# A change to a kernel

A Trainium2 kernel in Tile. Each change is traced through the code before it is run; then its result is given, and at the end why.

## The inputs

From the reference program:

~~~python
D_MODEL = 1024
BATCH = 1
SEQ = 256
DEPTH = 1
HEAD_DIM = 64
FOX_HEADS = 8
NSA_HEADS = 8
NSA_KV_GROUPS = 2
NSA_HPG = NSA_HEADS // NSA_KV_GROUPS
FOX_WIDTH = FOX_HEADS * HEAD_DIM
NSA_WIDTH = NSA_HEADS * HEAD_DIM
NSA_KV_WIDTH = NSA_KV_GROUPS * HEAD_DIM
CMP_BLOCK = 32
CMP_STRIDE = 16
SEL_BLOCK = 64
SEL_TOPN = 16
WINDOW = 512
FOX_Q_BLOCK = 128
NSA_Q_BLOCK = 64
REL_BUCKETS = 32
REL_MAX_DIST = 128
N_EXPERTS = 32
TOP_K = 4
D_EXPERT = D_MODEL
SWIGLU_LIMIT = 7.0
SWIGLU_ALPHA = 1.702
MOE_BLOCK = 256
RMS_EPS = 1e-6
NEG = -1e30
BIG = 1e9
IN_SIZES = (FOX_WIDTH, FOX_WIDTH, FOX_WIDTH, FOX_HEADS, NSA_WIDTH,
            NSA_KV_WIDTH, NSA_KV_WIDTH, NSA_KV_WIDTH, NSA_KV_WIDTH, NSA_KV_WIDTH, NSA_KV_WIDTH,
            3 * NSA_HEADS, D_MODEL, D_MODEL)
IN_WIDTH = sum(IN_SIZES)
kernel_name = "hybrid_fox_nsa_moe_block"
_drawn_inputs = setup_inputs
def setup_inputs(seed: int = 0) -> dict:
    key = jax.random.key(seed)
    ks = jax.random.split(key, 32)
    f32 = jnp.float32
    L, D, E, F = DEPTH, D_MODEL, N_EXPERTS, D_EXPERT
    def nrm(k, shape, s):
        return jax.random.normal(k, shape, f32) * s
    return {
        "x": nrm(ks[0], (BATCH, SEQ, D), 1.0),
        "c": nrm(ks[1], (BATCH, D), 1.0),
        "w_ada": nrm(ks[2], (L, D, 6 * D), 0.5 * D ** -0.5),
        "b_ada": nrm(ks[3], (L, 6 * D), 0.02),
        "g_mix_pre": 1.0 + nrm(ks[4], (L, D), 0.05),
        "g_mix_post": 1.0 + nrm(ks[5], (L, D), 0.05),
        "w_in": nrm(ks[6], (L, D, IN_WIDTH), D ** -0.5),
        "b_forget": jax.random.uniform(ks[7], (L, FOX_HEADS), f32, 3.0, 6.0),
        "pe_k": nrm(ks[8], (L, CMP_BLOCK, HEAD_DIM), 0.5),
        "pe_v": nrm(ks[9], (L, CMP_BLOCK, HEAD_DIM), 0.5),
        "w_cmp_k": nrm(ks[10], (L, CMP_BLOCK * HEAD_DIM, HEAD_DIM), (CMP_BLOCK * HEAD_DIM) ** -0.5),
        "w_cmp_v": nrm(ks[11], (L, CMP_BLOCK * HEAD_DIM, HEAD_DIM), (CMP_BLOCK * HEAD_DIM) ** -0.5),
        "w_fox_proj": nrm(ks[12], (L, FOX_WIDTH, D), FOX_WIDTH ** -0.5),
        "w_nsa_proj": nrm(ks[13], (L, NSA_WIDTH, D), NSA_WIDTH ** -0.5),
        "w_mix_out": nrm(ks[14], (L, D, D), D ** -0.5),
        "rel_bias": nrm(ks[15], (REL_BUCKETS, NSA_HEADS), 0.5),
        "g_ffn_pre": 1.0 + nrm(ks[16], (L, D), 0.05),
        "g_ffn_post": 1.0 + nrm(ks[17], (L, D), 0.05),
        "w_router": nrm(ks[18], (L, D, E), D ** -0.5),
        "b_router": nrm(ks[19], (L, E), 0.01),
        "w_gate": nrm(ks[20], (L, E, D, F), D ** -0.5),
        "b_gate": nrm(ks[21], (L, E, F), 0.01),
        "w_up": nrm(ks[22], (L, E, D, F), D ** -0.5),
        "b_up": nrm(ks[23], (L, E, F), 0.01),
        "w_down": nrm(ks[24], (L, E, F, D), F ** -0.5),
        "b_down": nrm(ks[25], (L, E, D), 0.01),
    }
def setup_inputs(seed=0):
    import zlib
    import numpy as np
    out = dict(_drawn_inputs(seed))
    spreads = {}
    factors = {'pe_k': 8.0,
     'g_ffn_post': 4.176,
     'b_router': 3.065,
     'b_gate': 8.0,
     'b_up': 8.0,
     'b_down': 8.0}
    for name, (base, spread) in spreads.items():
        noise = np.random.default_rng([zlib.crc32(name.encode()), seed]).standard_normal(out[name].shape)
        drawn = base * np.exp(spread * noise) if base else spread * noise
        out[name] = __import__('jax').numpy.asarray(drawn.astype(out[name].dtype))
    for name, factor in factors.items():
        out[name] = (out[name] * factor).astype(out[name].dtype)
    return out
~~~

## The kernel

This version passes the check below. Parts that the changes do not touch are left out, as marked.

~~~python
import math
from contextlib import ExitStack
import numpy as np
import concourse.bass as bass
import concourse.tile as tile
from concourse import mybir
from concourse._compat import with_exitstack
F32 = mybir.dt.float32
F32R = mybir.dt.float32r
BF = mybir.dt.bfloat16
I32 = mybir.dt.int32
U32 = mybir.dt.uint32
AF = mybir.ActivationFunctionType
OP = mybir.AluOpType
AX = mybir.AxisListType
ET = mybir.EngineType
S, D = 256, 1024
KT = D // 128
NE, TOPK = 32, 4
NBUCKET, MAXDIST = 32, 128
NEG = -1e30
EPS = 1e-6
LIMIT, ALPHA = 7.0, 1.702
CH = 64
C_ID, C_IOTA, C_SLOT, C_ES, C_QM, C_NP = 0, 128, 256, 259, 291, 297
C_U, C_CM, C_BD, C_RV, C_HS, C_FL, C_NF = 0, 128, 384, 392, 394, 402, 530
P_C, P_BADA, P_GPRE, P_GPOST, P_GFPRE, P_GFPOST, P_PEK, P_PEV, P_BF, P_BR, P_N = (
# ... lines 28 to 58 left out
def block_kernel(ctx: ExitStack, tc: tile.TileContext, consts_d, buck_d, params_d, relb_d, x_d, xT_d, wada_d, win_d,
                 wc_d, wfox_d, wnsa_d, wmix_d, wr_d, bias_d, wg_d, wu_d, wd_d, out_d):
    nc = tc.nc
    PS = bass.MemoryType.PSUM
    pers = ctx.enter_context(tc.tile_pool(name="pers", bufs=1, side="left"))
    pz = ctx.enter_context(tc.tile_pool(name="two", bufs=1, side="left"))
    A_BUFS, B_BUFS, C_BUFS, SPLITS = 7, 5, 3, 3
    poolA = ctx.enter_context(tc.tile_pool(name="strA", bufs=A_BUFS, side="left"))
    ring = [(poolA, "wa")] * A_BUFS
    ring_pos = [0]
    def stream(src, cut=False):
        pool, tag = ring[ring_pos[0] % len(ring)]
        ring_pos[0] += 1
        t = pool.tile([128, 2048], F32, name=tag, tag=tag, **({"bufs": SPLITS} if tag == "sp" else {}))
        n, cols = src.shape[1], src.shape[2]
        v = t[:, :n * cols].rearrange("p (a b) -> p a b", a=n)
        if cut:
            nc.sync.dma_start(v[:, :n // 2, :], src[:, :n // 2, :])
            nc.sync.dma_start(v[:, n // 2:, :], src[:, n // 2:, :])
        else:
            nc.sync.dma_start(v, src)
        return v
    frA = ctx.enter_context(ExitStack())
    fa = frA.enter_context(tc.tile_pool(name="frA", bufs=1, side="right"))
    frC = ctx.enter_context(ExitStack())
    fc = frC.enter_context(tc.tile_pool(name="frC", bufs=1, side="right"))
    frB = ctx.enter_context(ExitStack())
    fb = frB.enter_context(tc.tile_pool(name="frB", bufs=1, side="right"))
    frP = ctx.enter_context(ExitStack())
    pp = frP.enter_context(tc.tile_pool(name="psF", bufs=1, space=PS))
    par = pers.tile([128, P_N], F32, name="par")
    nc.sync.dma_start(par, params_d)
    cst = pers.tile([128, C_NP], F32, name="cst")
    nc.sync.dma_start(cst, consts_d[:, :C_NP])
    xt = pers.tile([128, 2, D], F32, name="xt")
    nc.sync.dma_start(xt, x_d.rearrange("(i p) d -> p i d", p=128))
    ident = cst[:, C_ID:C_ID + 128]
    iota1 = cst[:, C_IOTA:C_IOTA + 128]
    def load_ada(v, qs=range(4)):
        src = wada_d.rearrange("(n p) k -> p n k", p=128)
        for q in qs:
            ada_w[v, q] = stream(src[:, 8 * v + 2 * q:8 * v + 2 * q + 2, :])
    ada_w = {}
    buck = fb.tile([32, 768], F32, name="buck", tag="L3p", bufs=2)
    nc.sync.dma_start(buck, buck_d)
    relb = fb.tile([32, 8], F32, name="relb")
# ... lines 105 to 112 left out
    cstF = fa.tile([128, C_NF], F32, name="cstF")
    ucum = cstF[:, C_U:C_U + 128]
    def ps_pj(name="pj"):
        return pp.tile([128, 512], F32, name=name, tag="pj", bufs=2)
    def ps_s(name="sS"):
        return pp.tile([128, 2, 512], F32, name=name, tag="sS", bufs=2)
    def ps_t(name="pT"):
        return pp.tile([128, 512], F32, name=name, tag="pT", bufs=1)
    def ps_o(name="pO"):
        return pp.tile([128, 512], F32, name=name, tag="pO", bufs=1)
    small = pers
    def rsqrt(v, name):
        w = pers.tile([128, 4], F32, name=name)
        wi = w.bitcast(I32)
        nc.vector.tensor_scalar(w[:, 0:1], v[:, 0:1], 1.0 / D, EPS, op0=OP.mult, op1=OP.add)
        nc.vector.scalar_tensor_tensor(w[:, 0:1], v[:, 1:2], 1.0 / D, w[:, 0:1], op0=OP.mult, op1=OP.add)
        nc.vector.tensor_scalar(wi[:, 1:2], wi[:, 0:1], 1, None, op0=OP.arith_shift_right)
        nc.vector.tensor_scalar(wi[:, 2:3], wi[:, 1:2], -1.0, float(0x5f3759df), op0=OP.mult, op1=OP.add)
        nc.vector.tensor_scalar(w[:, 0:1], w[:, 0:1], -0.5, None, op0=OP.mult)
        y, t = w[:, 2:3], w[:, 3:4]
        for _ in range(3):
            nc.vector.tensor_scalar(t, w[:, 0:1], y, y, op0=OP.mult, op1=OP.mult)
            nc.vector.tensor_scalar(y, t, 1.5, y, op0=OP.add, op1=OP.mult)
        return y
    def square_sum(src, scr, ss):
        nc.scalar.activation(scr, src, AF.Square, accum_out=ss)
    ones = fa.tile([128, 128], F32, name="ones")
    nc.gpsimd.memset(ones, 1.0)
    scol = pers.tile([128, 8], F32, name="scol")
    nc.scalar.activation(scol, par[:, P_C:P_C + 8], AF.Sigmoid)
    nc.vector.tensor_tensor(scol, par[:, P_C:P_C + 8], scol, op=OP.mult)
    cb_ = pers.tile([128, D], F32, name="cbc")
    for b in range(2):
        ps = ps_pj("cbp")
# ... lines 147 to 149 left out
    xn = fc.tile([128, 4, D], F32, name="xn", tag="mg")
    xn = [xn[:, i, :] for i in range(2)]
    ss = pers.tile([128, 2, 2], F32, name="xss")
# ... lines 153 to 160 left out
    rrev = fb.tile([8, 384], F32, name="rrev", tag="p0", bufs=2)
# ... lines 162 to 164 left out
    adaT = pers.tile([128, 48], F32, name="adaT")
    def ada(v, qs=range(4)):
        for q in qs:
            for r in range(2):
                n = 8 * v + 2 * q + r
                w = ada_w[v, q][:, r, :]
                nc.vector.tensor_tensor_reduce(out=w, in0=w, in1=cb_, scale=1.0,
                                               scalar=par[:, P_BADA + n:P_BADA + n + 1], op0=OP.mult, op1=OP.add,
                                               accum_out=adaT[:, n:n + 1])
    SH1, SC1, GA1, SH2, SC2, GA2 = (adaT[:, 8 * i:8 * i + 8] for i in range(6))
    a1 = pers.tile([128, KT], F32, name="a1")
    def win_src(c0, cols, h):
        return win_d.rearrange("(k p) c -> p k c", p=128)[:, 4 * h:4 * h + 4, c0:c0 + cols]
    BLK = [("fk", 1312, 512), ("fq", 1824, 512),
           ("fv", 2336, 512), ("mf0", 2848, 512), ("mf1", 3360, 512), ("mn0", 3872, 512), ("mn1", 4384, 512)]
    blk_w = {}
    def load_blk(i):
        nm, c0, cols = BLK[i]
        blk_w[nm] = [stream(win_src(c0, cols, h)) for h in range(2)]
# ... lines 184 to 187 left out
    biasf = pers.tile([96, D], F32, name="biasf")
    nc.sync.dma_start(biasf, bias_d)
    wr = fa.tile([128, KT, 32], F32, name="wr")
    nc.sync.dma_start(wr, wr_d.rearrange("p (k e) -> p k e", k=KT))
    hhi = pz.tile([128, KT, S], F32R, name="hhi", tag="hzh")
    hlo = pz.tile([128, KT, S], F32R, name="hlo", tag="hzl")
    def split(w, n, cols):
        t = pz.tile([128, 2, 1024], F32R, name="wsp", tag="sp", bufs=SPLITS)
        hi, lo = t[:, 0, :], t[:, 1, :]
        hv = hi[:, :n * cols].rearrange("p (a b) -> p a b", a=n)
        lv = lo[:, :n * cols].rearrange("p (a b) -> p a b", a=n)
        nc.scalar.copy(hv, w)
        nc.vector.tensor_tensor(lv, w, hv.bitcast(F32), op=OP.subtract)
        return hv, lv
    def mm_T(ps, q, hv, lv):
        for k2 in range(2):
            kt = 2 * q + k2
            for ct in range(4):
                o = ps[ct // 2][:, (ct % 2) * 256:(ct % 2 + 1) * 256]
                c = slice(ct * 128, (ct + 1) * 128)
                nc.tensor.matmul(o, hv[:, k2, c], hhi[:, kt, :], start=(kt == 0 and ct % 2 == 0), stop=False,
                                 skip_group_check=True)
                nc.tensor.matmul(o, hv[:, k2, c], hlo[:, kt, :], start=False, stop=False, skip_group_check=True)
                nc.tensor.matmul(o, lv[:, k2, c], hhi[:, kt, :], start=False, stop=(kt == KT - 1),
                                 skip_group_check=True)
    def mm_N(ps, q, hv, lv):
        cols = hv.shape[2]
        for k2 in range(2):
            kt = 2 * q + k2
            for i in range(2):
                t = slice(i * 128, (i + 1) * 128)
                nc.tensor.matmul(ps[i][:, :cols], hhi[:, kt, t], hv[:, k2, :], start=(kt == 0), stop=False)
                nc.tensor.matmul(ps[i][:, :cols], hlo[:, kt, t], hv[:, k2, :], start=False, stop=False)
                nc.tensor.matmul(ps[i][:, :cols], hhi[:, kt, t], lv[:, k2, :], start=False, stop=(kt == KT - 1))
    def pairs(ps):
        return [ps[b].rearrange("p (a t) -> p a t", a=2) for b in range(2)]
    def proj_T(ws, evac):
        ps = [ps_pj("pjT") for _ in range(2)]
        for q in range(4):
            mm_T(ps, q, *split(ws[q // 2][:, 2 * (q % 2):2 * (q % 2) + 2, :], 2, 512))
        for b, v in enumerate(pairs(ps)):
            evac(b, v)
    def proj_N(ws, evac):
        ps = [ps_pj("pjN") for _ in range(2)]
        for q in range(4):
            mm_N(ps, q, *split(ws[q // 2][:, 2 * (q % 2):2 * (q % 2) + 2, :], 2, 512))
        for i in range(2):
            evac(i, ps[i])
    ps_small = [ps_pj("pjN") for _ in range(2)]
    ps_cmp, ps_nq = [[t[:, b, :] for b in range(2)] for t in (ps_s("pjC"), ps_s("pjQ"))]
    for q in range(4):
# ... lines 239 to 248 left out
        for k2 in range(2):
            kt = 2 * q + k2
            src = pt[:, k2 * 256:(k2 + 1) * 256]
            f = fb.tile([128, S], F32, name="hf", tag="p1", bufs=2)
# ... lines 253 to 258 left out
    BT = fb.tile([128, 8, 256], F32, name="BT")
# ... lines 260 to 264 left out
    vs = fb.tile([128, 2, 128], F32, name="vs")
    vw = fb.tile([128, 2, 128], F32, name="vw")
    zf = fb.tile([128, 2, 8], F32, name="zf")
    zg = fb.tile([128, 2, 24], F32, name="zg")
    def ev_small(i, ps):
        nc.vector.tensor_copy(vs[:, i, :], ps[:, 0:128])
        nc.scalar.copy(vw[:, i, :], ps[:, 128:256])
        nc.vector.tensor_tensor(zf[:, i, :], ps[:, 256:264], par[:, P_BF:P_BF + 8], op=OP.add)
        nc.vector.tensor_copy(zg[:, i, :], ps[:, 264:288])
    for i in range(2):
        ev_small(i, ps_small[i])
    lf = fb.tile([128, 2, 8], F32, name="lf")
    nc.scalar.activation(lf, zf, AF.Abs)
    nc.scalar.activation(lf, lf, AF.Exp, scale=-1.0)
    gts = fb.tile([128, 2, 24], F32, name="gts")
# ... lines 280 to 283 left out
    lf4 = fb.tile([128, 2, 4, 32], F32, name="lf4")
# ... lines 285 to 292 left out
    cumf = fb.tile([128, S], F32, name="cumf", tag="p1", bufs=2)
    XC = fb.tile([128, S], BF, name="XC")
    xt2 = fb.tile([128, S], BF, name="xt2", tag="p1", bufs=2)
# ... lines 296 to 300 left out
    hs = pers.tile([128, 8], BF, name="hs")
    nc.vector.tensor_copy(hs, cstF[:, C_HS:C_HS + 8])
    hsn = pers.tile([128, 8], BF, name="hsn")
    nc.vector.tensor_scalar(hsn, cstF[:, C_HS:C_HS + 8], -1.0, None, op0=OP.mult)
    xpk = fb.tile([128, 16, 2, 16], F32, name="xpk", tag="p0", bufs=2)
    xpv = fb.tile([128, 16, 2, 16], F32, name="xpv", tag="p0", bufs=2)
    nc.gpsimd.memset(xpk, 0.0)
    nc.gpsimd.memset(xpv, 0.0)
    ks = fb.tile([128, S], F32, name="ks")
    kw = fb.tile([128, S], F32, name="kw")
# ... lines 311 to 326 left out
    kcb = fb.tile([128, 2, 16], F32, name="kcb")
# ... lines 328 to 334 left out
    vbd = fb.tile([128, 8, 64], F32, name="vbd")
# ... lines 336 to 343 left out
    qn = fb.tile([128, 4, S], F32, name="qn")
    def ev_scale(dst):
        def f(b, ps):
            nc.scalar.mul(dst[:, 2 * b:2 * b + 2, :], ps, 0.125)
        return f
    def ev_copy(dst):
        def f(b, ps):
            nc.vector.tensor_copy(dst[:, 2 * b:2 * b + 2, :], ps)
        return f
    for b, v in enumerate(pairs(ps_nq)):
        ev_scale(qn)(b, v)
    qf = fb.tile([128, 4, S], F32, name="qf")
    kf = fb.tile([128, 4, S], F32, name="kf")
    vf = fb.tile([128, 2, 512], F32, name="vf")
    load_blk(0)
    proj_T(blk_w["fk"], ev_copy(kf))
    cb = fb.tile([128, 2, 4, 2, 16], F32, name="cb")
# ... lines 361 to 369 left out
    lc = fb.tile([128, 16, 16], F32, name="lc")
    nc.vector.tensor_tensor(lc, psc[:, :256].rearrange("p (a c) -> p a c", c=16),
                            cb.rearrange("p i j g c -> p (i j g) c"), op=OP.add)
    mc = fb.tile([128, 16], F32, name="mc")
# ... lines 374 to 387 left out
    pcT = fb.tile([128, S], F32, name="pcT_s")
    nc.scalar.copy(pcT, ppc[:, :S])
    y_hi, y_lo = {}, {}
    for br in ("n", "f"):
        y_hi[br] = fc.tile([128, 4, S], F32R, name="yhi" + br)
        y_lo[br] = fc.tile([128, 4, S], F32R, name="ylo" + br)
    def scores(q, k, sps, extra=None):
        for i, o, n in ((1, 0, 256), (0, 256, 128)):
            for g in range(2):
                h = slice(64 * g, 64 * g + 64)
                nc.tensor.matmul(sps[:, g, o:o + n], q[h, i * 128:(i + 1) * 128], k[h, 0:n], start=(i == 1),
                                 stop=(extra is None), skip_group_check=True)
        if extra is not None:
            extra(sps)
    def softmax(sps, bias, gate):
        L = fb.tile([128, 2, 384], F32, name="L", tag="L3p", bufs=2)
        m = fb.tile([128, 2, 2], F32, name="m", tag="m", bufs=3)
        s = fb.tile([128, 2, 2], F32, name="s", tag="s", bufs=3)
# ... lines 406 to 419 left out
    def attend(L, v, ops, first, last):
# ... lines 421 to 424 left out
        p0 = fb.tile([128, 2, 256], F32, name="p0", tag="p0", bufs=2)
# ... lines 426 to 429 left out
        p1 = fb.tile([128, 2, 128], F32, name="p1", tag="p1", bufs=2)
# ... lines 431 to 437 left out
    def y_out(br, j, ops):
        nc.scalar.copy(y_hi[br][:, j, :], ops[:, :S])
        nc.vector.tensor_tensor(y_lo[br][:, j, :], ops[:, :S], y_hi[br].bitcast(F32)[:, j, :], op=OP.subtract)
    def nsa_pair(j):
        ops = ps_o("nO")
        nc.tensor.matmul(ops[:, :S], vbd[:, 2 * j:2 * j + 2, :].rearrange("p g d -> p (g d)"), pcT, start=True, stop=False,
                         skip_group_check=True)
        for b, (k, v) in enumerate(((ks, vs), (kw, vw))):
            sps = ps_s("nS")
            scores(qn[:, j, :], k, sps)
            L = softmax(sps, lambda g: BT[:, 4 * g + j, :], gj[:, :, j, :, 1 + b])
            attend(L, lambda g, kt: v[:, kt, 64 * g:64 * g + 64], ops, False, b == 1)
        y_out("n", j, ops)
    cm = cstF[:, C_CM:C_CM + 256]
    def fox_pair(j):
        def decay(sps):
            for g in range(2):
                h = 2 * j + g
                for i, o, n in ((1, 0, 256), (0, 256, 128)):
                    nc.tensor.matmul(sps[:, g, o:o + n], hsn[:, h:h + 1].to_broadcast([128, 128]), XC[:, 0:n],
                                     start=False, stop=False, skip_group_check=True)
                    nc.tensor.matmul(sps[:, g, o:o + n], XC[:, i * 128:(i + 1) * 128],
                                     hs[:, h:h + 1].to_broadcast([128, n]), start=False, stop=True,
                                     skip_group_check=True)
# ... lines 462 to 464 left out
        L = softmax(sps, lambda g: cm, None)
        attend(L, lambda g, kt: vf[:, kt, (2 * j + g) * 64:(2 * j + g + 1) * 64], ops, True, True)
        y_out("f", j, ops)
    mg = fc.tile([128, 16, S], F32, name="mg", tag="mg")
    def ev_mg(c):
        def f(b, ps):
            (nc.scalar.copy if b else nc.vector.tensor_copy)(mg[:, 4 * c + 2 * b:4 * c + 2 * b + 2, :], ps)
        return f
# ... lines 473 to 486 left out
    def ev_fv(i, ps):
        (nc.scalar.copy if i else nc.vector.tensor_copy)(vf[:, i, :], ps)
# ... lines 489 to 496 left out
    poolB = ctx.enter_context(tc.tile_pool(name="strB", bufs=B_BUFS, side="left", reuse_waits="tile"))
    ring_pos[0] = 0
    ring[:] = [(poolA, "wa")] * 6 + [(poolB, "wb")] * 2
    def rows_src(w, k0, n):
        return w.rearrange("(k p) c -> p k c", p=128)[:, k0:k0 + n, :]
# ... lines 502 to 506 left out
    zhi = pz.tile([128, KT, S], F32R, name="zhi", tag="hzh")
    zlo = pz.tile([128, KT, S], F32R, name="zlo", tag="hzl")
    gp1 = pers.tile([128, KT], F32, name="gp1")
    nc.vector.tensor_tensor(gp1, GA1, par[:, P_GPOST:P_GPOST + 8], op=OP.mult)
    a2 = pers.tile([128, KT], F32, name="a2")
    nc.vector.tensor_scalar(a2, SC2, 1.0, None, op0=OP.add)
    nc.vector.tensor_tensor(a2, a2, par[:, P_GFPRE:P_GFPRE + 8], op=OP.mult)
    G1 = fa.tile([128, D], F32, name="G1")
# ... lines 515 to 548 left out
    wr2 = fa.tile([128, KT, 32], F32, name="wr2")
# ... lines 550 to 556 left out
    rcs = pers.tile([128, 1], F32, name="rcs")
# ... lines 558 to 560 left out
    rcb = pers.tile([128, 32], F32, name="rcb")
    nc.vector.tensor_tensor(rcb, prc[:, 0:32], par[:, P_BR:P_BR + 32], op=OP.add)
    def route(src, h, i, buf, acc):
        pt = ps_pj("nT")
        for g in range(4):
            nc.tensor.transpose(pt[:, g * 128:(g + 1) * 128], src[:, g * 128:(g + 1) * 128], ident)
        nc.scalar.copy(buf, pt)
        for g in range(4):
            nc.tensor.matmul(acc[32 * g:32 * g + 32, i * 128:(i + 1) * 128], wr2[:, 4 * h + g, :],
                             buf[:, g * 128:(g + 1) * 128], start=(h == 0 and i == 0), stop=(h == 1),
                             skip_group_check=True, tile_position=(0, 32 * g))
    def gather_groups(acc, pool, name):
        rpart = pool.tile([128, S], F32, name=name)
        nc.scalar.copy(rpart, acc[:, :S])
        pl = ps_o(name)
        for i in range(2):
            nc.tensor.matmul(pl[:, i * 32:i * 32 + 32], rpart[:, i * 128:(i + 1) * 128], cst[:, C_ES:C_ES + 32],
                             start=True, stop=True)
        return pl
    frD = ctx.enter_context(ExitStack())
    fd = frD.enter_context(tc.tile_pool(name="frD", bufs=1, side="right", reuse_waits="tile"))
# ... lines 582 to 586 left out
    xlg = pers.tile([128, 2, 32], F32, name="xlg")
# ... lines 588 to 590 left out
    poolC = ctx.enter_context(tc.tile_pool(name="strC", bufs=C_BUFS, side="left", reuse_waits="tile"))
    frE = ctx.enter_context(ExitStack())
    fe = frE.enter_context(tc.tile_pool(name="frE", bufs=1, side="right", reuse_waits="tile"))
    mx = [ps_s("mix") for _ in range(2)]
    mgs = [fe.tile([128, 2, 512], F32, name=f"mgs{h}") for h in range(2)]
    ss = pers.tile([128, 2, 2], F32, name="mss")
    prm = ps_t("rM")
    for h in range(2):
# ... lines 599 to 616 left out
        for i in range(2):
            route(mgs[h][:, i, :], h, i, fe.tile([128, 512], F32, name="mTc", tag="mTc", bufs=2), prm)
    r1 = [rsqrt(ss[:, i], f"mrs{i}") for i in range(2)]
    prl = gather_groups(prm, fe, "rMp")
    ss2 = pers.tile([128, 2, 2], F32, name="yss")
# ... lines 622 to 630 left out
    lg = pers.tile([128, 2, 32], F32, name="lg")
    for i in range(2):
        nc.vector.scalar_tensor_tensor(lg[:, i, :], xlg[:, i, :], r2[i], rcb, op0=OP.mult, op1=OP.add)
    v8 = pers.tile([128, 2, 8], F32, name="v8")
    i8 = pers.tile([128, 2, 8], U32, name="i8")
# ... lines 636 to 638 left out
    f8 = pers.tile([128, 2, 8], F32, name="f8")
    nc.vector.tensor_scalar(f8, i8, 1.0, None, op0=OP.add)
    oh = fa.tile([128, 2, 32, 4], F32, name="oh")
    M = pers.tile([128, 2, 32], F32, name="M")
    Mb = pers.tile([128, 2, 32], BF, name="Mb")
# ... lines 644 to 648 left out
    ub = fa.tile([128, 2, 128], BF, name="ub")
# ... lines 650 to 657 left out
    pos = pers.tile([128, 2, 32], F32, name="pos")
    nc.vector.tensor_tensor(pos, pq[:, :64].rearrange("p (i e) -> p i e", i=2), M, op=OP.mult)
    cnt = pers.tile([1, 32], I32, name="cnt")
    nc.vector.tensor_copy(cnt, pq[0:1, 64:96])
    cmaxf = pers.tile([1, 1], F32, name="cmaxf")
    nc.vector.tensor_reduce(cmaxf, pq[0:1, 64:96], axis=AX.X, op=OP.max)
    cmax = pers.tile([1, 1], I32, name="cmax")
# ... lines 665 to 671 left out
    mo = ctx.enter_context(tc.tile_pool(name="moe", bufs=1, side="right", reuse_waits="tile"))
    pm = ctx.enter_context(tc.tile_pool(name="psM", bufs=1, space=PS))
    res = {}
    def new_yacc():
        res["y"] = pz.tile([128, 2, D], F32, name="yacc", tag="hzh")
        nc.gpsimd.memset(res["y"], 0.0)
    def ps_w(name="pw"):
        return pm.tile([128, 512], F32, name=name, tag="pw", bufs=4)
    def ps_x(name="px"):
        return pm.tile([128, 512], F32, name=name, tag="px", bufs=2)
    def ps_c(name="pcc"):
        return pm.tile([128, 512], F32, name=name, tag="pcc", bufs=2)
    def gather(ohs, xg):
        for b in range(2):
            ps = ps_x("gx")
            for k in range(4):
                kt = 4 * b + k
                for i in range(2):
                    pe = nc.tensor.matmul(ps[:, k * 128:(k + 1) * 128], xt[:, i, kt * 128:(kt + 1) * 128], ohs[:, i],
                                          start=(i == 0), stop=(i == 1))
            for k in range(4):
                kt = 4 * b + k
                src = ps[:, k * 128:(k + 1) * 128]
                if k % 2:
                    act_ = nc.scalar.activation(xg[:, kt, :], src, AF.Identity, bias=SH2[:, kt:kt + 1],
                                                scale=a2[:, kt:kt + 1])
                else:
                    dve = nc.vector.tensor_scalar(xg[:, kt, :], src, a2[:, kt:kt + 1], SH2[:, kt:kt + 1], op0=OP.mult,
                                                  op1=OP.add)
        return pe, act_, dve
    def glu(gps, act):
        n = act.shape[1]
        nc.vector.tensor_scalar(act, gps, LIMIT, None, op0=OP.min)
        sgm = mo.tile([128, 512], F32, name="sgm", tag="sgm")[:, :n]
        nc.scalar.activation(sgm, act, AF.Sigmoid, scale=ALPHA)
        nc.vector.tensor_tensor(act, act, sgm, op=OP.mult)
    def lift(ups, act):
        nc.vector.tensor_scalar(ups, ups, -LIMIT, LIMIT, op0=OP.max, op1=OP.min)
        nc.vector.scalar_tensor_tensor(act, ups, 1.0, act, op0=OP.add, op1=OP.mult)
    def weigh(dps, wsl, hi, lo):
        nc.scalar.activation(hi, dps, AF.Copy, scale=wsl)
        nc.vector.scalar_tensor_tensor(lo, dps, wsl, hi.bitcast(F32), op0=OP.mult, op1=OP.subtract)
    def combine(ys, st):
        for i in range(2):
            for h in range(2):
                cps = ps_c("cc")
                for n in range(2):
                    nc.tensor.matmul(cps, st[:, i * 128:(i + 1) * 128], ys[n][:, h * 512:(h + 1) * 512], start=(n == 0),
                                     stop=(n == 1))
                dst = res["y"][:, i, h * 512:(h + 1) * 512]
                nc.vector.tensor_tensor(dst, cps, dst, op=OP.add)
    def slot_rows(e, st, shift, col):
        pb_ = ps_x("pb")
        nc.tensor.matmul(pb_[:, :S], esel[:, e:e + 1].to_broadcast([32, 128]), posT, start=True, stop=True)
        nc.vector.tensor_scalar(st, pb_[:, :S], -float(shift), cst[:, C_SLOT + col:C_SLOT + col + 1], op0=OP.add,
                                op1=OP.is_equal)
    def onehot(e, c, reps):
        oh1 = mo.tile([128, 2, 128], F32, name="oh1", tag="oh1")
        w = 128 // reps
        for i in range(2):
            src = pos[:, i, e:e + 1]
            if c:
                pc_ = mo.tile([128, 1], F32, name="posc", tag="posc", bufs=2)
                nc.vector.tensor_scalar(pc_, src, -128.0 * c, None, op0=OP.add)
                src = pc_
            nc.vector.tensor_scalar(oh1[:, i, :].rearrange("p (a s) -> p a s", a=reps),
                                    iota1[:, None, :w].to_broadcast([128, reps, w]), src, r2[i], op0=OP.is_equal,
                                    op1=OP.mult)
        return oh1
    def slot_weights(e, c, reps):
        oh1 = onehot(e, c, reps)
        wsl = mo.tile([128, 4], F32, name="wsl", tag="wsl", bufs=2)
        pw_ = ps_x("pwsl")
        for i in range(2):
            nc.tensor.matmul(pw_[:, 0:1], oh1[:, i], W[:, i, e:e + 1], start=(i == 0), stop=(i == 1))
        if reps == 1:
            nc.vector.tensor_copy(wsl[:, 0:1], pw_[:, 0:1])
        else:
            q = C_QM if reps == 4 else C_QM + 4
            nc.vector.tensor_scalar(wsl[:, 0:reps], cst[:, q:q + reps], pw_[:, 0:1], None, op0=OP.mult)
        return wsl
    def turn(act, aT):
        n = act.shape[1]
        pt = ps_x("aTp")
        for b in range(n // 128):
            nc.tensor.transpose(pt[:, b * 128:(b + 1) * 128], act[:, b * 128:(b + 1) * 128], ident)
        nc.scalar.copy(aT[:, 0:n], pt[:, 0:n])
    def products(ps, e, m, lhs, w, reps):
        M, N = 128 // reps, min(512, D // reps)
        for r in range(reps):
            k = slice(32 * m, 32 * m + 32)
            nc.tensor.matmul(ps[r * M:(r + 1) * M, :N], cst[k, C_ES + e:C_ES + e + 1].to_broadcast([32, M]),
                             biasf[k, r * N:(r + 1) * N], start=True, stop=False, skip_group_check=True,
                             tile_position=(32 * m, r * M))
        for kt in range(KT):
            for r in range(reps):
                nc.tensor.matmul(ps[r * M:(r + 1) * M, :N], lhs(kt), w[kt // 2][:, kt % 2, r * N:(r + 1) * N],
                                 start=False, stop=(kt == KT - 1), skip_group_check=True, tile_position=(0, r * M))
    def products_128(e, m, lhs, w):
        ps = [ps_w("full") for _ in range(2)]
        k = slice(32 * m, 32 * m + 32)
        for h in range(2):
            nc.tensor.matmul(ps[h], cst[k, C_ES + e:C_ES + e + 1].to_broadcast([32, 128]),
                             biasf[k, h * 512:(h + 1) * 512], start=True, stop=False)
        for kt in range(KT):
            rows = w(kt) if callable(w) else w[kt // 2][:, kt % 2, :]
            for h in range(2):
                nc.tensor.matmul(ps[h], lhs(kt), rows[:, h * 512:(h + 1) * 512], start=False, stop=(kt == KT - 1))
        return ps
    engs = [ET.PE, ET.Activation, ET.DVE]
    xg, rv, act, ysst = {}, {}, {}, {}
    def load_w(w, e):
        if (w.name, e) in ahead:
            return ahead.pop((w.name, e))
        return [stream(rows_src(w[e], 2 * a, 2), cut=w is wd_d and e == NE - 1 and a == 3) for a in range(4)]
    first = [stream(rows_src(wg_d[0], 2 * a, 2)) for a in (2, 3)]
    ahead = {}
    for w, e in ((wu_d, 0), (wg_d, 1), (wu_d, 1), (wd_d, 0)):
        ahead[w.name, e] = load_w(w, e)
    two = []
    for a, tag in enumerate(("hzh", "hzl")):
        t = pz.tile([128, 2, D], F32, name="w" + tag, tag=tag)
        nc.sync.dma_start(t, rows_src(wg_d[0], 2 * a, 2))
        two.append(t)
    ahead[wg_d.name, 0] = two + first
    def by_count(e, few, many):
        with tc.If(rv[e] > CH, preferred_fallthrough_block=False) as cmp:
            many()
        with cmp.Else():
            with tc.If(rv[e] > 32, preferred_fallthrough_block=False) as cmp2:
                few(2)
            with cmp2.Else():
                few(4)
    def gather_pair(e):
        o2 = mo.tile([128, 2, 2, CH], F32, name="oh2", tag="oh2")
        for i in range(2):
            for d in range(2):
                nc.vector.tensor_scalar(o2[:, i, d], iota1[:, :CH], pos[:, i, e + d:e + d + 1], r2[i], op0=OP.is_equal,
                                        op1=OP.mult)
        x2 = mo.tile([128, KT, 2, CH], F32, name="xg2", tag="xg", bufs=2)
        last = gather(o2.rearrange("p i d s -> p i (d s)"), x2.rearrange("p k e s -> p k (e s)"))
        with ExitStack() as order:
            for ins in last:
                order.enter_context(tc.issue_after(ins.ins))
            for d in range(2):
                xg[e + d] = x2[:, :, d, :]
                rv[e + d] = nc.values_load(cnt[0:1, e + d:e + d + 1], engines=engs)
    def big(name):
        return mo.tile([128, D], F32, name=name, tag="big")
    def gate_full(w, e, c, x1, a):
        gather(onehot(e, c, 1), x1)
        ps = products_128(e, 0, lambda kt: x1[:, kt, :], w)
        for h in range(2):
            glu(ps[h], a[:, h * 512:(h + 1) * 512])
    def up_full(w, e, x1, a):
        ps = products_128(e, 1, lambda kt: x1[:, kt, :], w)
        for h in range(2):
            lift(ps[h], a[:, h * 512:(h + 1) * 512])
    def turn_full(a, aT):
        for h in range(2):
            turn(a[:, h * 512:(h + 1) * 512], aT[:, h * 512:(h + 1) * 512])
    def down_full(w, e, c, aT, ys, st):
        dps = products_128(e, 2, lambda kt: aT[:, kt * 128:(kt + 1) * 128], w)
        wsl = slot_weights(e, c, 1)
        slot_rows(e, st, 128 * c, 2)
        for h in range(2):
            weigh(dps[h], wsl[:, 0:1], ys[0][:, h * 512:(h + 1) * 512], ys[1][:, h * 512:(h + 1) * 512])
    def new_act():
        return mo.tile([128, D], F32, name="act", tag="act", bufs=2)
    def new_ys():
        t = pz.tile([128, 2, D], F32R, name="ys", tag="hzl")
        return [t[:, n, :] for n in range(2)], mo.tile([128, S], F32R, name="st", tag="st")
    def new_x1():
        return big("xg1").rearrange("p (k s) -> p k s", k=KT)
    def expert_gate(e):
        w = load_w(wg_d, e)
        act[e], x1 = new_act(), new_x1()
        xg[e] = xg[e], x1
        def few(reps):
            n = D // reps
            ps = ps_w("gate")
            products(ps, e, 0, lambda kt: xg[e][0][:, kt, 0:128 // reps], w, reps)
            glu(ps[:, :n], act[e][:, 0:n])
        by_count(e, few, lambda: gate_full(w, e, 0, x1, act[e]))
    def expert_up(e, before):
        w = load_w(wu_d, e)
        def few(reps):
            before()
            n = D // reps
            ps = ps_w("up")
            products(ps, e, 1, lambda kt: xg[e][0][:, kt, 0:128 // reps], w, reps)
            lift(ps[:, :n], act[e][:, 0:n])
        def many():
            before()
            up_full(w, e, xg[e][1], act[e])
        by_count(e, few, many)
    def expert_down(e, w):
        ys, st = ysst[e] = new_ys()
        aT = big("aT")
        def few(reps):
            n = D // reps
            turn(act[e][:, 0:n], aT[:, 0:n])
            av = aT[:, 0:n].rearrange("p (b r s) -> p b r s", b=n // 128, r=reps)
            dps = ps_w("dn")
            products(dps, e, 2, lambda kt: av[:, kt % (n // 128), kt // (n // 128), :], w, reps)
            wsl = slot_weights(e, 0, reps)
            slot_rows(e, st, 0, 0 if reps == 4 else 1)
            s = mo.tile([128, 512], F32, name="s", tag="sgm")[:, :n]
            nc.scalar.copy(s, dps[:, :n])
            for r in range(reps):
                c = slice(r * n, (r + 1) * n)
                weigh(s, wsl[:, r:r + 1], ys[0][:, c], ys[1][:, c])
        def many():
            turn_full(act[e], aT)
            down_full(w, e, 0, aT, ys, st)
        by_count(e, few, many)
    def overflow():
        def rows_of(w, e):
            def f(kt):
                t = mo.tile([128, D], F32, name="wrow", tag="xg", bufs=2)
                nc.sync.dma_start(t, w[e][kt * 128:(kt + 1) * 128, :])
                return t
            return f
        with tc.If(nc.values_load(cmax, min_val=0, max_val=S) > 128, preferred_fallthrough_block=False):
            for e in range(NE):
                r_e = nc.values_load(cnt[0:1, e:e + 1], min_val=0, max_val=S)
                with tc.If(r_e > 128, preferred_fallthrough_block=False):
                    x1, a, aT = new_x1(), pz.tile([128, 2, D], F32, name="acto", tag="hzl")[:, 0, :], big("aT")
                    gate_full(rows_of(wg_d, e), e, 1, x1, a)
                    up_full(rows_of(wu_d, e), e, x1, a)
                    turn_full(a, aT)
                    ys, st = new_ys()
                    down_full(rows_of(wd_d, e), e, 1, aT, ys, st)
                    combine(ys, st)
    gather_pair(0)
    e4 = pers.tile([128, 2, 4], F32, name="e4")
    s4 = pers.tile([128, 2, 4], F32, name="s4")
# ... lines 909 to 913 left out
    den = pers.tile([128, 2], F32, name="den")
    nc.vector.tensor_reduce(den, e4, axis=AX.X, op=OP.add)
    nc.vector.reciprocal(den, den)
    nc.vector.tensor_tensor(e4, e4, den[:, :, None].to_broadcast([128, 2, 4]), op=OP.mult)
    W = pers.tile([128, 2, 32], F32, name="W")
    oh = mo.tile([128, 2, 32, 4], F32, name="ohW", tag="oh1")
    for i in range(2):
        nc.vector.tensor_tensor(oh[:, i], cst[:, C_IOTA:C_IOTA + 32][:, :, None].to_broadcast([128, 32, 4]),
                                f8[:, i, None, 0:4].to_broadcast([128, 32, 4]), op=OP.is_equal)
        nc.vector.tensor_tensor(oh[:, i], oh[:, i], e4[:, i, None, :].to_broadcast([128, 32, 4]), op=OP.mult)
    nc.vector.tensor_reduce(W, oh, axis=AX.X, op=OP.add)
    r2i = pers.tile([128, 2], F32, name="r2i")
    for i in range(2):
# ... lines 927 to 931 left out
    esel = pers.tile([32, 32], BF, name="esel")
    nc.vector.tensor_copy(esel, cst[:32, C_ES:C_ES + 32])
    posT = pers.tile([32, S], BF, name="posT")
    nc.vector.tensor_copy(posT, pqt[:32, :S])
    gp2 = pers.tile([128, KT], F32, name="gp2")
    for e in range(NE + 1):
        if NE - 10 < e < NE - 1 and e % 2 == 0:
            q = (e - NE + 8) // 2
            load_ada(5, (q,))
            ada(5, (q,))
        if e == NE - 1:
            nc.vector.tensor_tensor(gp2, GA2, par[:, P_GFPOST:P_GFPOST + 8], op=OP.mult)
        if e == NE:
            G2 = mo.tile([128, D], F32, name="G2", tag="act", bufs=2)
            for b in range(2):
                pt = ps_x("gT2")
                for k in range(4):
                    nc.tensor.transpose(pt[:, k * 128:(k + 1) * 128],
                                        gp2[:, 4 * b + k:4 * b + k + 1].to_broadcast([128, 128]), ident)
                nc.scalar.copy(G2[:, b * 512:(b + 1) * 512], pt)
        if e < NE:
            expert_gate(e)
            if e == 0:
                new_yacc()
            if e % 2 == 1 and e + 1 < NE:
                gather_pair(e + 1)
            expert_up(e, (lambda: combine(*ysst[e - 2])) if e > 1 else (lambda: None))
        if e:
            w = load_w(wd_d, e - 1)
            if e == NE - 1:
                overflow()
            if e == NE:
                combine(*ysst[NE - 2])
            expert_down(e - 1, w)
    combine(*ysst[NE - 1])
    ss = pers.tile([128, 2, 2], F32, name="oss")
    yacc = res["y"]
    yg = pz.tile([128, 2, D], F32, name="yg", tag="hzl")
    yg = [yg[:, i, :] for i in range(2)]
    for i in range(2):
        sq = mo.tile([128, D], F32, name="osq", tag="xg", bufs=2)
        for h in range(2):
            c = slice(h * 512, (h + 1) * 512)
            square_sum(yacc[:, i, c], sq[:, c], ss[:, i, h:h + 1])
            nc.gpsimd.tensor_tensor(yg[i][:, c], yacc[:, i, c], G2[:, c], op=OP.mult)
    r = [rsqrt(ss[:, i], f"ors{i}") for i in range(2)]
    for i in range(2):
        for h in range(2):
            c = slice(h * 512, (h + 1) * 512)
            nc.vector.scalar_tensor_tensor(yacc[:, i, c], yg[i][:, c], r[i], xt[:, i, c], op0=OP.mult, op1=OP.add)
            nc.sync.dma_start(out_d[i * 128:(i + 1) * 128, c], yacc[:, i, c])
def kernel(**inputs):
    import concourse.bacc as _bacc
    from concourse.bass_utils import run_bass_kernel_spmd as _run
    a = {k: np.asarray(v) for k, v in inputs.items()}
    f = lambda n: np.ascontiguousarray(a[n][0])
    col = lambda v: np.ascontiguousarray(v.reshape(-1, 128).T)
    rep = lambda v: np.broadcast_to(v.reshape(1, -1), (128, v.size))
    def pe(v):
        w = v.reshape(16, 2, 64).transpose(2, 1, 0).reshape(64, 32)
        return np.concatenate([w, w], 0)
    c, b = shape_constants()
    params = np.concatenate([col(a["c"][0]), col(a["b_ada"][0]), col(a["g_mix_pre"][0]), col(a["g_mix_post"][0]),
                             col(a["g_ffn_pre"][0]), col(a["g_ffn_post"][0]), pe(a["pe_k"][0]), pe(a["pe_v"][0]),
                             rep(a["b_forget"][0]), rep(a["b_router"][0])], 1)
    w = a["w_in"][0]
    o = dict(fq=0, fk=512, fv=1024, ff=1536, nq=1544, kcm=2056, vcm=2184, ksl=2312, vsl=2440, kwn=2568, vwn=2696,
             ng=2824, mf=2848, mn=3872)
    cut = lambda n, k: w[:, o[n]:o[n] + k]
    nq = cut("nq", 512).reshape(D, 2, 4, 64).transpose(0, 2, 1, 3).reshape(D, 512)
    w_in = np.concatenate([cut("vsl", 128), cut("vwn", 128), cut("ff", 8), cut("ng", 24),
                           cut("kcm", 128), cut("vcm", 128), cut("ksl", 128), cut("kwn", 128), nq,
                           cut("fk", 512), cut("fq", 512), cut("fv", 512), cut("mf", 1024), cut("mn", 1024)], 1)
    cmpw = lambda n: a[n][0].reshape(16, 128, 64).transpose(1, 0, 2).reshape(128, 1024)
    w_ada = a["w_ada"][0].T
    arrays = {
        "consts": c, "bucket_consts": b, "params": params, "rel_bias": a["rel_bias"],
        "x": a["x"][0], "xT": a["x"][0].T, "w_ada": w_ada, "w_in": w_in, "w_cmp": np.concatenate([cmpw("w_cmp_k"), cmpw("w_cmp_v")], 1),
        "w_fox_proj": a["w_fox_proj"][0],
        "w_nsa_proj": a["w_nsa_proj"][0].reshape(2, 4, 64, D).transpose(1, 0, 2, 3).reshape(512, D),
        "w_mix_out": a["w_mix_out"][0],
        "w_router": a["w_router"][0].reshape(KT, 128, NE).transpose(1, 0, 2).reshape(128, KT * NE),
        "biases": np.concatenate([a["b_gate"][0], a["b_up"][0], a["b_down"][0]], 0),
        "w_gate": a["w_gate"][0], "w_up": a["w_up"][0], "w_down": a["w_down"][0],
    }
    nc = _bacc.Bacc("TRN2", target_bir_lowering=False, num_devices=1)
    feed, args = {}, []
    for n, v in arrays.items():
        v = np.ascontiguousarray(v)
        feed[f"in_{n}_dram"] = v
        args.append(nc.dram_tensor(f"in_{n}_dram", v.shape, mybir.dt.from_np(v.dtype), kind="ExternalInput").ap())
    args.append(nc.dram_tensor("out_0_dram", (S, D), F32, kind="ExternalOutput").ap())
    with tile.TileContext(nc) as tc:
        block_kernel(tc, *args)
    r = _run(nc, [feed], core_ids=[0])
    return r.results[0]["out_0_dram"].reshape(1, S, D)
~~~

## The check

Each version is built for the chip and then run in the instruction-level simulator with its race detector on. The run must end, and the outputs must be finite and agree with the reference within bounds. A version can fail by a data race, a semaphore race, a deadlock, NaN or inf, wrong values, a read of memory that it has not written, or a refusal by the build. The simulator fills memory that was never written with NaN and refuses most reads of bytes that still belong to an earlier tile. Tile gives a tile its slot at its first write; tiles of one tag take their slots in the order in which the code first writes them, while other ready work may be reordered; a deadlock over slots is found when the kernel is built. The race detector takes semaphore waits and drains, with what follows from them, as order. Queue order serves between TensorE's matmuls and transposes, except in the row-tile case below; on another engine it does not order a compute instruction's write after an earlier compute instruction's read, whatever the distance. It also counts as data races, when nothing orders them, two engines on one PSUM bank and 32-partition quadrant, reads included; two matmuls from different row tiles of one tiling mode into one bank and quadrant; and two Pool instructions in which different Q7 cores both read or both write the same 16 partitions, the cores being counted from each operand's start partition. A wait on an engine's compute instruction covers its earlier compute instructions. Most reads of SBUF or PSUM bytes last written under another tensor's name are refused, padding included.

## Change 1, to the kernel above

~~~diff
--- before.py
+++ after.py
@@ -711,13 +711,15 @@
     def weigh(dps, wsl, hi, lo):
         nc.scalar.activation(hi, dps, AF.Copy, scale=wsl)
         nc.vector.scalar_tensor_tensor(lo, dps, wsl, hi.bitcast(F32), op0=OP.mult, op1=OP.subtract)
+    def add_slots(ps, ys, st, i, h, start, stop):
+        for n in range(2):
+            nc.tensor.matmul(ps, st[:, i * 128:(i + 1) * 128], ys[n][:, h * 512:(h + 1) * 512],
+                             start=(start and n == 0), stop=(stop and n == 1))
     def combine(ys, st):
         for i in range(2):
             for h in range(2):
                 cps = ps_c("cc")
-                for n in range(2):
-                    nc.tensor.matmul(cps, st[:, i * 128:(i + 1) * 128], ys[n][:, h * 512:(h + 1) * 512], start=(n == 0),
-                                     stop=(n == 1))
+                add_slots(cps, ys, st, i, h, True, True)
                 dst = res["y"][:, i, h * 512:(h + 1) * 512]
                 nc.vector.tensor_tensor(dst, cps, dst, op=OP.add)
     def slot_rows(e, st, shift, col):
@@ -767,8 +769,7 @@
             for r in range(reps):
                 nc.tensor.matmul(ps[r * M:(r + 1) * M, :N], lhs(kt), w[kt // 2][:, kt % 2, r * N:(r + 1) * N],
                                  start=False, stop=(kt == KT - 1), skip_group_check=True, tile_position=(0, r * M))
-    def products_128(e, m, lhs, w):
-        ps = [ps_w("full") for _ in range(2)]
+    def products_128(ps, e, m, lhs, w):
         k = slice(32 * m, 32 * m + 32)
         for h in range(2):
             nc.tensor.matmul(ps[h], cst[k, C_ES + e:C_ES + e + 1].to_broadcast([32, 128]),
@@ -777,7 +778,6 @@
             rows = w(kt) if callable(w) else w[kt // 2][:, kt % 2, :]
             for h in range(2):
                 nc.tensor.matmul(ps[h], lhs(kt), rows[:, h * 512:(h + 1) * 512], start=False, stop=(kt == KT - 1))
-        return ps
     engs = [ET.PE, ET.Activation, ET.DVE]
     xg, rv, act, ysst = {}, {}, {}, {}
     def load_w(w, e):
@@ -818,24 +818,26 @@
                 rv[e + d] = nc.values_load(cnt[0:1, e + d:e + d + 1], engines=engs)
     def big(name):
         return mo.tile([128, D], F32, name=name, tag="big")
-    def gate_full(w, e, c, x1, a):
+    def gate_full(ps, w, e, c, x1, a):
         gather(onehot(e, c, 1), x1)
-        ps = products_128(e, 0, lambda kt: x1[:, kt, :], w)
+        products_128(ps, e, 0, lambda kt: x1[:, kt, :], w)
         for h in range(2):
             glu(ps[h], a[:, h * 512:(h + 1) * 512])
-    def up_full(w, e, x1, a):
-        ps = products_128(e, 1, lambda kt: x1[:, kt, :], w)
+    def up_full(ps, w, e, x1, a):
+        products_128(ps, e, 1, lambda kt: x1[:, kt, :], w)
         for h in range(2):
             lift(ps[h], a[:, h * 512:(h + 1) * 512])
     def turn_full(a, aT):
         for h in range(2):
             turn(a[:, h * 512:(h + 1) * 512], aT[:, h * 512:(h + 1) * 512])
-    def down_full(w, e, c, aT, ys, st):
-        dps = products_128(e, 2, lambda kt: aT[:, kt * 128:(kt + 1) * 128], w)
+    def down_full(dps, w, e, c, aT, ys, st):
+        products_128(dps, e, 2, lambda kt: aT[:, kt * 128:(kt + 1) * 128], w)
         wsl = slot_weights(e, c, 1)
         slot_rows(e, st, 128 * c, 2)
         for h in range(2):
             weigh(dps[h], wsl[:, 0:1], ys[0][:, h * 512:(h + 1) * 512], ys[1][:, h * 512:(h + 1) * 512])
+    def new_ps():
+        return [ps_w() for _ in range(2)]
     def new_act():
         return mo.tile([128, D], F32, name="act", tag="act", bufs=2)
     def new_ys():
@@ -844,46 +846,43 @@
     def new_x1():
         return big("xg1").rearrange("p (k s) -> p k s", k=KT)
     def expert_gate(e):
-        w = load_w(wg_d, e)
+        w, ps = load_w(wg_d, e), new_ps()
         act[e], x1 = new_act(), new_x1()
         xg[e] = xg[e], x1
         def few(reps):
             n = D // reps
-            ps = ps_w("gate")
-            products(ps, e, 0, lambda kt: xg[e][0][:, kt, 0:128 // reps], w, reps)
-            glu(ps[:, :n], act[e][:, 0:n])
-        by_count(e, few, lambda: gate_full(w, e, 0, x1, act[e]))
+            products(ps[0], e, 0, lambda kt: xg[e][0][:, kt, 0:128 // reps], w, reps)
+            glu(ps[0][:, :n], act[e][:, 0:n])
+        by_count(e, few, lambda: gate_full(ps, w, e, 0, x1, act[e]))
     def expert_up(e, before):
-        w = load_w(wu_d, e)
+        w, ps = load_w(wu_d, e), new_ps()
         def few(reps):
             before()
             n = D // reps
-            ps = ps_w("up")
-            products(ps, e, 1, lambda kt: xg[e][0][:, kt, 0:128 // reps], w, reps)
-            lift(ps[:, :n], act[e][:, 0:n])
+            products(ps[0], e, 1, lambda kt: xg[e][0][:, kt, 0:128 // reps], w, reps)
+            lift(ps[0][:, :n], act[e][:, 0:n])
         def many():
             before()
-            up_full(w, e, xg[e][1], act[e])
+            up_full(ps, w, e, xg[e][1], act[e])
         by_count(e, few, many)
     def expert_down(e, w):
         ys, st = ysst[e] = new_ys()
-        aT = big("aT")
+        aT, dps = big("aT"), new_ps()
         def few(reps):
             n = D // reps
             turn(act[e][:, 0:n], aT[:, 0:n])
             av = aT[:, 0:n].rearrange("p (b r s) -> p b r s", b=n // 128, r=reps)
-            dps = ps_w("dn")
-            products(dps, e, 2, lambda kt: av[:, kt % (n // 128), kt // (n // 128), :], w, reps)
+            products(dps[0], e, 2, lambda kt: av[:, kt % (n // 128), kt // (n // 128), :], w, reps)
             wsl = slot_weights(e, 0, reps)
             slot_rows(e, st, 0, 0 if reps == 4 else 1)
             s = mo.tile([128, 512], F32, name="s", tag="sgm")[:, :n]
-            nc.scalar.copy(s, dps[:, :n])
+            nc.scalar.copy(s, dps[0][:, :n])
             for r in range(reps):
                 c = slice(r * n, (r + 1) * n)
                 weigh(s, wsl[:, r:r + 1], ys[0][:, c], ys[1][:, c])
         def many():
             turn_full(act[e], aT)
-            down_full(w, e, 0, aT, ys, st)
+            down_full(dps, w, e, 0, aT, ys, st)
         by_count(e, few, many)
     def overflow():
         def rows_of(w, e):
@@ -897,11 +896,11 @@
                 r_e = nc.values_load(cnt[0:1, e:e + 1], min_val=0, max_val=S)
                 with tc.If(r_e > 128, preferred_fallthrough_block=False):
                     x1, a, aT = new_x1(), pz.tile([128, 2, D], F32, name="acto", tag="hzl")[:, 0, :], big("aT")
-                    gate_full(rows_of(wg_d, e), e, 1, x1, a)
-                    up_full(rows_of(wu_d, e), e, x1, a)
+                    gate_full(new_ps(), rows_of(wg_d, e), e, 1, x1, a)
+                    up_full(new_ps(), rows_of(wu_d, e), e, x1, a)
                     turn_full(a, aT)
                     ys, st = new_ys()
-                    down_full(rows_of(wd_d, e), e, 1, aT, ys, st)
+                    down_full(new_ps(), rows_of(wd_d, e), e, 1, aT, ys, st)
                     combine(ys, st)
     gather_pair(0)
     e4 = pers.tile([128, 2, 4], F32, name="e4")
@@ -961,25 +960,27 @@
             if e == NE - 1:
                 overflow()
             if e == NE:
-                combine(*ysst[NE - 2])
+                total = {(i, h): (ps_w if h else ps_c)("tot") for i in range(2) for h in range(2)}
+                for (i, h), ps in total.items():
+                    nc.tensor.matmul(ps, ident, res["y"][:, i, h * 512:(h + 1) * 512], start=True, stop=False)
+                    add_slots(ps, *ysst[NE - 2], i, h, False, False)
             expert_down(e - 1, w)
-    combine(*ysst[NE - 1])
+    for (i, h), ps in total.items():
+        add_slots(ps, *ysst[NE - 1], i, h, False, True)
     ss = pers.tile([128, 2, 2], F32, name="oss")
-    yacc = res["y"]
-    yg = pz.tile([128, 2, D], F32, name="yg", tag="hzl")
-    yg = [yg[:, i, :] for i in range(2)]
+    yg = [mo.tile([128, D], F32, name="yg0", tag="big"), mo.tile([128, D], F32, name="yg1", tag="act", bufs=2)]
     for i in range(2):
         sq = mo.tile([128, D], F32, name="osq", tag="xg", bufs=2)
         for h in range(2):
             c = slice(h * 512, (h + 1) * 512)
-            square_sum(yacc[:, i, c], sq[:, c], ss[:, i, h:h + 1])
-            nc.gpsimd.tensor_tensor(yg[i][:, c], yacc[:, i, c], G2[:, c], op=OP.mult)
+            square_sum(total[i, h], sq[:, c], ss[:, i, h:h + 1])
+            nc.vector.tensor_tensor(yg[i][:, c], total[i, h], G2[:, c], op=OP.mult)
     r = [rsqrt(ss[:, i], f"ors{i}") for i in range(2)]
     for i in range(2):
         for h in range(2):
             c = slice(h * 512, (h + 1) * 512)
-            nc.vector.scalar_tensor_tensor(yacc[:, i, c], yg[i][:, c], r[i], xt[:, i, c], op0=OP.mult, op1=OP.add)
-            nc.sync.dma_start(out_d[i * 128:(i + 1) * 128, c], yacc[:, i, c])
+            nc.vector.scalar_tensor_tensor(xt[:, i, c], yg[i][:, c], r[i], xt[:, i, c], op0=OP.mult, op1=OP.add)
+            nc.sync.dma_start(out_d[i * 128:(i + 1) * 128, c], xt[:, i, c])
 def kernel(**inputs):
     import concourse.bacc as _bacc
     from concourse.bass_utils import run_bass_kernel_spmd as _run
~~~

### Trace

1. Hunks, in order.
   - `add_slots` is split out of `combine` and takes `start`/`stop` flags; it still writes `ps_c` tiles (tag `pcc`, 2 banks).
   - `products_128`, `gate_full`, `up_full` and `down_full` receive their PSUM tiles; `new_ps` makes two `pw` tiles (tag has 4 banks).
   - `expert_gate`, `expert_up` and `expert_down` call `new_ps` before `by_count`, so all branches share the tiles. `overflow` passes `new_ps()` three times per expert.
   - At `e == NE`, four `total` tiles (2 `pcc`, 2 `pw`) receive `ident @ res["y"]` and then the slots of expert 30. After the loop they receive the slots of expert 31.
   - The tail reads `total`, puts `yg` on tags `big` and `act`, moves the product from GpSimd to VectorE, and writes the result into `xt`.

2. `combine` with `add_slots(cps, ys, st, i, h, True, True)`: n=0 gives start=True, stop=False; n=1 gives start=False, stop=True. These are the old flags, and the operands are unchanged.

3. PSUM count for `psM`: `pw` 4, `px` 2, `pcc` 2, which is 8 banks. Each tile is [128,512] F32, or 2048 bytes, exactly one bank. Nothing is added.

4. Do shared `pw` tiles starve the tag?
   - First trip, e=0: gate takes two tiles and up takes two. The down of e=0 comes at e=1, after gate(1) and up(1).
   - Each tile's last reader (`glu`, `lift`, `weigh`, or `nc.scalar.copy(s, dps[0][:, :n])`) sits in the same `by_count` as its writer. No `pw` tile therefore outlives its block until e=32.
   - Middle trip, e=10: gate(10), up(10), down(9) make six tiles in sequence over four slots. Each waits only on a finished earlier block, which gives no cycle.

5. `ps[1]` is written only in `many`. In `few`, `products(ps[0], ...)` writes `ps[0][:, :n]` and `glu(ps[0][:, :n], ...)` reads the same n columns: N=min(512, 1024/reps) is 256 at reps=4 and 512 at reps=2, equal to n. No branch reads `ps[1]` without `products_128` having written it in that branch. The shape of this, a tile made outside and first written inside the branches, already exists for `aT`, where ScalarE writes and TensorE reads in every branch. Tile's tracking supplies the semaphores.

6. Slots at e=32. In write order the `pw` tiles are tot(0,1), tot(1,1), then `dps[0]` and `dps[1]` of `expert_down(31)`. The tag holds four, so two open totals and two working tiles fit exactly. Earlier `pw` tiles, from up(31), overflow and down(30), end at e=31. At e=32 there is no gate or up, since `if e < NE` excludes them.
   Does anything ask for a third `pcc` slot while tot(0,0) and tot(1,0) are held? `expert_down` uses `turn`, `slot_weights` and `slot_rows`, all on `ps_x`, and `overflow()` with its `combine` ran at e=31. No request is left that could wait for ever.

7. Could an open accumulation be destroyed by matmuls of `expert_down(31)`? The Trainium skill's PSUM page says a `first_mm` matmul clears bits over the 2 KiB bank it writes, in the quadrants written, and only that bank. The totals each own a bank, so the start=True matmuls of `products`, `turn` and the `px` users land elsewhere. In a total, the identity matmul has start=True and covers all 128 partitions and 512 columns. The four following matmuls have start=False, and the last has stop=True through `stop and n == 1`. Each of them adds, because the bits are set.

8. Operands of the identity matmul: `ident` is F32 [128,128] and `res["y"][:, i, ...]` is F32 [128,512], so both sides have one dtype, as in `products_128`. The add is ident.T @ y = y. The slot matmuls keep F32R on both sides. Accumulation is in fp32, so changing dtype within the group does not alter the sum's format.

9. Are the sums complete? Up(e) combines `ysst[e-2]`; at e=31 that is 29, so `res["y"]` holds 0 to 29 plus the overflow rows when `total` is started at e=32. Then 30 and 31 are added by `add_slots`. Every expert is counted once. `res["y"]` is written in full by the memset before any combine.

10. Lifetimes of `ys` (tag `hzl`, one slot) and `st` (one slot): `ysst[30]` is read by `add_slots` in the `e == NE` block, which precedes `expert_down(31)` where the next `ys` is first written. The last pair is read after the loop. The old `yg` on `hzl` is gone, which removes a waiter.

11. New `yg` slots. `yg0` on `big` (one slot) follows `aT` of down(31), whose last reader is `products` or `products_128`. `yg1` on `act` (two slots): the order is act[30], act[31], G2, yg1. G2 took act[30]'s slot after down(30); yg1 takes act[31]'s after `turn` in down(31). G2 stays live beside it, since it is read for i=1, and two slots suffice. Both `yg` tiles are written over c = 0:512 and 512:1024 before the reads.

12. Tail engines. `square_sum(total[i, h], ...)` is a ScalarE read of PSUM, followed by a VectorE `tensor_tensor` with one PSUM input and `G2` in SBUF. The PSUM page allows one PSUM tensor input for VectorE, and moving this off GpSimd is necessary because GpSimd cannot touch PSUM. Two engines read one bank, which the same page calls a collision if simultaneous. Both reads are of one tile, and Tile serializes any same-bank pair of two engines within a tensor. The passing `gather` has ScalarE and VectorE reading one `ps` under that same ordering.

13. The in-place write `xt[:, i, c]` has input and output at identical addresses, element for element, with each position read as the residual before it is stored. Earlier readers include the TensorE gathers, tracked as write-after-read. The halves are disjoint, and `nc.sync.dma_start(out_d..., xt[:, i, c])` follows its own write by a tracked dependency. The result is yg*r + x, as before.

14. `overflow`: each `new_ps()` gives two tiles, the same number `products_128` used to make, in the same order gate, up, down. No `total` is open then.

15. Left-out lines, including `attend` and `softmax`, are not touched by the change. The riskiest access is the group held open in two `pcc` and two `pw` banks across `expert_down(31)`. It is closed by `tag="pw", bufs=4` together with a down path that draws only two `pw` tiles and no `pcc`. No fault was found; the forecast is that the version passes.

Verdict before the run: it passes the check (chance of passing: 88 in 100).

### Result

The version passed the check.

## Why change 1 passed

A near version deadlocked:

~~~text
DeadlockException: Deadlock detected!
Tile full_24260 (needed by I-24247, BassTileConditionalBlock from kernel.py::800) is waiting for a slot of tag 'pw' of pool 'psM' (bufs=4); only 2 of that tag's slots are held (by tot_24229, tot_24231), but this control-flow block can't start until as many are free as its body uses.
If the tiles on a line above must be live at the same time, raise bufs= for their tag or give some of them another tag.
  line 1028, in kernel: with tile.TileContext(nc) as tc:
~~~

From that version to this one (the hunks that bear on the fault; 3 others are left out):

~~~diff
--- before.py
+++ after.py
@@ -770,6 +770,5 @@
                 nc.tensor.matmul(ps[r * M:(r + 1) * M, :N], lhs(kt), w[kt // 2][:, kt % 2, r * N:(r + 1) * N],
                                  start=False, stop=(kt == KT - 1), skip_group_check=True, tile_position=(0, r * M))
-    def products_128(e, m, lhs, w):
-        ps = [ps_w("full") for _ in range(2)]
+    def products_128(ps, e, m, lhs, w):
         k = slice(32 * m, 32 * m + 32)
         for h in range(2):
@@ -833,10 +831,12 @@
         for h in range(2):
             turn(a[:, h * 512:(h + 1) * 512], aT[:, h * 512:(h + 1) * 512])
-    def down_full(w, e, c, aT, ys, st):
-        dps = products_128(e, 2, lambda kt: aT[:, kt * 128:(kt + 1) * 128], w)
+    def down_full(dps, w, e, c, aT, ys, st):
+        products_128(dps, e, 2, lambda kt: aT[:, kt * 128:(kt + 1) * 128], w)
         wsl = slot_weights(e, c, 1)
         slot_rows(e, st, 128 * c, 2)
         for h in range(2):
             weigh(dps[h], wsl[:, 0:1], ys[0][:, h * 512:(h + 1) * 512], ys[1][:, h * 512:(h + 1) * 512])
+    def new_ps():
+        return [ps_w() for _ in range(2)]
     def new_act():
         return mo.tile([128, D], F32, name="act", tag="act", bufs=2)
@@ -847,38 +847,35 @@
         return big("xg1").rearrange("p (k s) -> p k s", k=KT)
     def expert_gate(e):
-        w = load_w(wg_d, e)
+        w, ps = load_w(wg_d, e), new_ps()
         act[e], x1 = new_act(), new_x1()
         xg[e] = xg[e], x1
         def few(reps):
             n = D // reps
-            ps = ps_w("gate")
-            products(ps, e, 0, lambda kt: xg[e][0][:, kt, 0:128 // reps], w, reps)
-            glu(ps[:, :n], act[e][:, 0:n])
-        by_count(e, few, lambda: gate_full(w, e, 0, x1, act[e]))
+            products(ps[0], e, 0, lambda kt: xg[e][0][:, kt, 0:128 // reps], w, reps)
+            glu(ps[0][:, :n], act[e][:, 0:n])
+        by_count(e, few, lambda: gate_full(ps, w, e, 0, x1, act[e]))
     def expert_up(e, before):
-        w = load_w(wu_d, e)
+        w, ps = load_w(wu_d, e), new_ps()
         def few(reps):
             before()
             n = D // reps
-            ps = ps_w("up")
-            products(ps, e, 1, lambda kt: xg[e][0][:, kt, 0:128 // reps], w, reps)
-            lift(ps[:, :n], act[e][:, 0:n])
+            products(ps[0], e, 1, lambda kt: xg[e][0][:, kt, 0:128 // reps], w, reps)
+            lift(ps[0][:, :n], act[e][:, 0:n])
         def many():
             before()
-            up_full(w, e, xg[e][1], act[e])
+            up_full(ps, w, e, xg[e][1], act[e])
         by_count(e, few, many)
     def expert_down(e, w):
         ys, st = ysst[e] = new_ys()
-        aT = big("aT")
+        aT, dps = big("aT"), new_ps()
         def few(reps):
             n = D // reps
             turn(act[e][:, 0:n], aT[:, 0:n])
             av = aT[:, 0:n].rearrange("p (b r s) -> p b r s", b=n // 128, r=reps)
-            dps = ps_w("dn")
-            products(dps, e, 2, lambda kt: av[:, kt % (n // 128), kt // (n // 128), :], w, reps)
+            products(dps[0], e, 2, lambda kt: av[:, kt % (n // 128), kt // (n // 128), :], w, reps)
             wsl = slot_weights(e, 0, reps)
             slot_rows(e, st, 0, 0 if reps == 4 else 1)
             s = mo.tile([128, 512], F32, name="s", tag="sgm")[:, :n]
-            nc.scalar.copy(s, dps[:, :n])
+            nc.scalar.copy(s, dps[0][:, :n])
             for r in range(reps):
                 c = slice(r * n, (r + 1) * n)
@@ -886,5 +883,5 @@
         def many():
             turn_full(act[e], aT)
-            down_full(w, e, 0, aT, ys, st)
+            down_full(dps, w, e, 0, aT, ys, st)
         by_count(e, few, many)
     def overflow():
~~~

The risky place is `expert_down(31)`, which runs while four totals are open. Two of those come from `ps_w`, so 2 of the 4 `pw` slots are held until the tail has read those totals, after the last `add_slots`.

Now `aT, dps = big("aT"), new_ps()` stands outside the branches. `many` uses both tiles and `few` uses `dps[0]`, so the whole conditional body draws 2 `pw` tiles. 2 + 2 = 4 fits `bufs=4`.

In the near version `products_128` made two `full` tiles inside `many`. `dps = ps_w("dn")` stood inside `few`, which is traced twice, as `few(2)` and `few(4)`. That is 2 + 1 + 1 = 4 tiles in one block.

The message supplies the rule: the block "can't start until as many are free as its body uses", with slots held only by `tot_24229` and `tot_24231`. Two were free. The largest single branch needs only 2 and would have fitted, so the tiles of all branches were likely added up; the message does not print the sum. The totals are released only by readers after the block, so the wait never ends.

Gate and up had the same in-branch tiles, but no total is open when they run.

The trace in hindsight. The forecast was right. Step 6 decided it: "two open totals and two working tiles fit exactly", with step 1's remark that all branches share the tiles. Recounted, 2 + 2 = 4 against `bufs=4`, and `pcc` is not asked for again. The trace does not say that this control-flow block, as the message puts it, "can't start until as many are free as its body uses", which is why sharing across branches matters here; that rule comes from the message. The pass settles, for the checker, the totals held open across `expert_down(31)`, the fp32 identity matmul sharing a group with F32R ones, the two engines reading one total, and the in-place write to `xt`. Nothing here was run on a chip.

To carry over. When PSUM tiles stay live across a Tile conditional, add the held slots of the tag to the tiles that all branches of the block together first write, not only the largest branch. Tiles made once outside and shared by the branches lower that sum.
